# A change to a kernel

A Trainium2 kernel in Tile. Each change is traced through the code before it is run; then its result is given, and at the end why.

## The inputs

From the reference program:

~~~python
D_MODEL = 2048
BATCH = 1
SEQ = 256
DEPTH = 1
HEAD_DIM = 128
A_Q_HEADS = 8
A_KV_HEADS = 2
A_GROUP = A_Q_HEADS // A_KV_HEADS
A_HALF_WINDOW = 128
A_BLOCK = 128
B_PATTERNS = ((128, 1), (512, 4), (2048, 16))
B_N_GROUPS = len(B_PATTERNS)
B_HEADS_PER_GROUP = 4
B_HEADS = B_N_GROUPS * B_HEADS_PER_GROUP
B_BLOCK = 64
N_BUCKETS = 32
MAX_DISTANCE = 1024
N_BIAS_HEADS = A_Q_HEADS + B_HEADS
A_Q_W = A_Q_HEADS * HEAD_DIM
A_KV_W = A_KV_HEADS * HEAD_DIM
B_W = B_HEADS * HEAD_DIM
B_OUT_W = B_HEADS_PER_GROUP * HEAD_DIM
IN_PROJ_W = A_Q_W + 2 * A_KV_W + 3 * B_W + 2 * D_MODEL
D_FF = 11 * D_MODEL // 4
CONV_WIDTH = 3
PLE_DIM = 256
RMS_EPS = 1e-6
NEG_INF = -1e30
kernel_name = "hybrid_gated_window_dilated_encoder"
_drawn_inputs = setup_inputs
def setup_inputs(seed: int = 0) -> dict:
    key = jax.random.key(seed)
    ks = jax.random.split(key, 20)
    f32 = jnp.float32
    def nrm(k, shape, scale):
        return jax.random.normal(k, shape, f32) * scale
    def gain(k, shape):
        return 1.0 + 0.05 * jax.random.normal(k, shape, f32)
    return {
        "x": nrm(ks[0], (BATCH, SEQ, D_MODEL), 1.0),
        "p": nrm(ks[1], (DEPTH, BATCH, SEQ, PLE_DIM), 1.0),
        "rel_bias_table": nrm(ks[2], (N_BUCKETS, N_BIAS_HEADS), 0.5),
        "attn_norm": gain(ks[3], (DEPTH, D_MODEL)),
        "w_in": nrm(ks[4], (DEPTH, D_MODEL, IN_PROJ_W), D_MODEL ** -0.5),
        "sink_a": nrm(ks[5], (DEPTH, A_Q_HEADS), 0.5),
        "w_branch_a": nrm(ks[6], (DEPTH, A_Q_W, D_MODEL), A_Q_W ** -0.5),
        "w_branch_b": nrm(ks[7], (DEPTH, B_OUT_W, D_MODEL), B_OUT_W ** -0.5),
        "w_out": nrm(ks[8], (DEPTH, D_MODEL, D_MODEL), D_MODEL ** -0.5),
        "ffn_norm": gain(ks[9], (DEPTH, D_MODEL)),
        "w_ffn_gate": nrm(ks[10], (DEPTH, D_MODEL, D_FF), D_MODEL ** -0.5),
        "w_ffn_up": nrm(ks[11], (DEPTH, D_MODEL, D_FF), D_MODEL ** -0.5),
        "conv_w": nrm(ks[12], (DEPTH, CONV_WIDTH, D_FF), CONV_WIDTH ** -0.5),
        "conv_b": nrm(ks[13], (DEPTH, D_FF), 0.02),
        "w_ffn_down": nrm(ks[14], (DEPTH, D_FF, D_MODEL), D_FF ** -0.5),
        "ple_norm": gain(ks[15], (DEPTH, D_MODEL)),
        "w_ple_gate": nrm(ks[16], (DEPTH, D_MODEL, D_MODEL), D_MODEL ** -0.5),
        "w_ple_proj": nrm(ks[17], (DEPTH, PLE_DIM, D_MODEL), PLE_DIM ** -0.5),
        "final_norm": gain(ks[18], (D_MODEL,)),
    }
def setup_inputs(seed=0):
    import zlib
    import numpy as np
    out = dict(_drawn_inputs(seed))
    spreads = {}
    factors = {'attn_norm': 6.223, 'sink_a': 8.0, 'conv_b': 25.226, 'ple_norm': 54.928, 'ffn_norm': 6.725}
    for name, (base, spread) in spreads.items():
        noise = np.random.default_rng([zlib.crc32(name.encode()), seed]).standard_normal(out[name].shape)
        drawn = base * np.exp(spread * noise) if base else spread * noise
        out[name] = __import__('jax').numpy.asarray(drawn.astype(out[name].dtype))
    for name, factor in factors.items():
        out[name] = (out[name] * factor).astype(out[name].dtype)
    return out
~~~

## The kernel

This version passes the check below. Parts that the changes do not touch are left out, as marked.

~~~python
import math
from collections import deque
from contextlib import ExitStack
from functools import partial
import numpy as np
import concourse.bass as bass
import concourse.tile as tile
from concourse import mybir
from concourse._compat import with_exitstack
F32 = mybir.dt.float32
FR = mybir.dt.float32r
AF = mybir.ActivationFunctionType
ALU = mybir.AluOpType
AX = mybir.AxisListType
P = 128
T = 256
D = 2048
KC = D // P
HD = 128
QH, KVH = 8, 2
GRP = QH // KVH
HALF_A = 128
PATTERNS = ((128, 1), (512, 4), (2048, 16))
NG, HG = 3, 4
BH = NG * HG
NH = QH + BH
NBUCK = 32
MAXD = 1024
FF = 11 * D // 4
FC = FF // P
FHALF = FC // 2
EPS = 1e-6
NEG = -1e30
SCALE = HD ** -0.5
PIECE = 16
SUB = 8
AW = 3 * P
BW = T + 1
HALVES = [slice(t * P, (t + 1) * P) for t in range(2)]
TWINS = [slice(t, T, 2) for t in range(2)]
GELU_C = math.sqrt(2.0 / math.pi)
QA, KA, VA = 0, 8, 10
QB, KB, VB = 12, 24, 36
GA, GB = 48, 64
def _bucket(rel):
    half = NBUCK // 2
    exact = half // 2
    n = np.abs(rel)
    side = np.where(rel > 0, half, 0)
    nf = np.maximum(n, 1).astype(np.float64)
    large = exact + (np.log(nf / exact) / math.log(MAXD / exact) * (half - exact)).astype(np.int64)
    return side + np.where(n < exact, n, np.minimum(large, half - 1))
def _plan():
    def project(kind, i, n):
        jobs.append((kind, i, n))
    jobs = []
    for g in range(KVH):
        project("k", g, KA + g)
    for h in range(FIRST - KVH):
        project("q", h, QA + h)
    jobs.append(("v", (0, 1), (VA, VA + 1)))
    for h in range(FIRST - KVH, QH):
        project("q", h, QA + h)
    for j in range(HG):
        if j == 0:
            jobs.append(("v", tuple(KVH + i for i in range(HG)), tuple(VB + i for i in range(HG))))
        for g in range(NG):
            project("k", KVH + g * HG + j, KB + g * HG + j)
        if j % 2 == 0:
            far = [g * HG + j + i for i in range(2) for g in range(1, NG)]
            jobs.append(("v", tuple(KVH + i for i in far), tuple(VB + i for i in far)))
        for g in range(NG):
            project("q", QH + g * HG + j, QB + g * HG + j)
    return jobs
FIRST = 7
START = FIRST + 1
WARM = 8
JOINT = 4
LAG = 2
JOINED = 2
WIDE = 2 * T
_JOBS = _plan()
NA = len(_JOBS)
ALT = "ZsZZsZZs"
GATES = ("sssssYYs", "YsYYsYYs", "YsYYsYYs", "YsYYsYYs")
OUTS = ("ZsZZsZZs", "ZZsZZsZs")
DOWN = ("YYsYsYsYsYs", "ZsZZsZsZsZs")
ORDER = {"D1": (0, 2, 1, 3, 5, 4, 6, 7)}
def _ffn(half):
    jobs = []
    for f in range(FHALF + LAG):
        if f < FHALF:
            jobs.append(("g", half * FHALF + f))
        if f >= LAG:
            jobs.append(("u", half * FHALF + f - LAG))
    return jobs
def _pieces():
    pieces, stages = [], {}
    def blocks(stage, items):
        stages[stage] = range(len(pieces), len(pieces) + len(items) // PIECE)
        for i in range(0, len(items), PIECE):
            pieces.append(("f", items[i:i + PIECE]))
    def quads(stage, n0, n1, pattern, k0=0):
        stages[stage] = range(len(pieces), len(pieces) + len(pattern))
        for i, c in enumerate(pattern):
            pair = ORDER[stage][i] if stage in ORDER else i
            a, b = k0 + 2 * pair, k0 + 2 * pair + 1
            pieces.append((c, [(n1, a), (n1, b), (n0, a), (n0, b)] if c == "Z" else
                           [(n1, a), (n0, a), (n1, b), (n0, b)] if c == "Y" else
                           [(n0, a), (n1, a), (n1, b), (n0, b)]))
    def wide(stage, n, chunks):
        stages[stage] = range(len(pieces), len(pieces) + chunks // 4)
        for k in range(0, chunks, 4):
            pieces.append(("w", [(n, k + i) for i in range(4)]))
    a = [("w_in", k, j[2]) for k in range(KC) for j in _JOBS[:FIRST]]
    for _, _, n in _JOBS[FIRST:]:
        a += [("w_in", k, c) for k in range(KC) for c in (n if isinstance(n, tuple) else (n,))]
    blocks("A", a)
    for j in range(4):
        quads("B%d" % j, ("w_in", GA * P + j * WIDE), ("w_in", GB * P + j * WIDE), GATES[j])
        wide("ba%d" % j, ("w_branch_a", j * WIDE), QH)
        wide("bb%d" % j, ("w_branch_b", j * WIDE), HG)
    for s in range(2):
        quads("D%d" % s, ("w_out", 2 * s * WIDE), ("w_out", (2 * s + 1) * WIDE), OUTS[s])
    for half in range(2):
        names = {"g": "w_ffn_gate", "u": "w_ffn_up"}
        jobs = [(names[kind], f) for kind, f in _ffn(half)]
        joint = 0 if half else JOINT
        e = [(name, k, f) for k in range(KC) for name, f in jobs[:joint]]
        e += [(name, k, f) for name, f in jobs[joint:] for k in range(KC)]
        blocks("E%d" % half, e)
        for s in range(2):
            quads("F%d%d" % (half, s), ("w_ffn_down", 2 * s * WIDE), ("w_ffn_down", (2 * s + 1) * WIDE),
                  DOWN[half], half * FHALF)
    for s in range(2):
        stages["pp%d" % s] = [len(pieces)]
        n0, n1 = ("w_ple_proj", 2 * s * WIDE), ("w_ple_proj", (2 * s + 1) * WIDE)
        pieces.append(("s", [(n0, 0), (n1, 0), (n1, 1), (n0, 1)]))
    wide("G2", ("w_ple_gate", 2 * WIDE), KC)
    quads("G0", ("w_ple_gate", 0), ("w_ple_gate", WIDE), ALT)
    wide("G3", ("w_ple_gate", 3 * WIDE), KC)
    return pieces, stages
_PIECES, _STAGES = _pieces()
_NPIECES = len(_PIECES)
def _unit_list():
    units, of = [], []
    for p, (kind, _) in enumerate(_PIECES):
        if p == 0:
            cuts = [(a, b, b) for a, b in ((0, 1), (1, 4), (4, 7), (7, 11), (11, PIECE))]
        elif kind == "Z":
            cuts = [(0, 8, 0), (8, 16, 8), (8, 20, 20)]
        elif kind == "Y":
            cuts = [(0, 8, 0), (8, 16, 4), (4, 16, 16)]
        else:
            cuts = [(0, 8, 8), (8, PIECE, PIECE)]
        of.append(list(range(len(units), len(units) + len(cuts))))
        units += [(p, *cut) for cut in cuts]
    return units, of
_UNITS, _UNITS_OF = _unit_list()
_FBLOCKS = [(u, o) for p, (kind, _) in enumerate(_PIECES) if kind == "f" for u in _UNITS_OF[p]
            for o in range(_UNITS[u][2] - _UNITS[u][1])]
_LAST_OF = {u: o for u, o in _FBLOCKS}
_EARLY = [0] + list(np.cumsum([_LAST_OF[u] + 1 for u in range(40)]))
STORE = {"w": 40, "v": 16}
RAW = 64
@with_exitstack
def _encoder(ctx: ExitStack, tc, xt, pt, xrow, cols, gainrow, table, onehot, mask, ident_in, wts, out):
    nc = tc.nc
    const = ctx.enter_context(tc.tile_pool(name="const", bufs=1))
    wpool = ctx.enter_context(tc.tile_pool(name="wpool", bufs=1))
    big = ctx.enter_context(tc.tile_pool(name="big", bufs=1))
    dram = ctx.enter_context(tc.tile_pool(name="dram", bufs=1, space=bass.MemoryType.DRAM))
    ps = ctx.enter_context(tc.tile_pool(name="ps", bufs=1, space=bass.MemoryType.PSUM))
    sc = ctx.enter_context(tc.tile_pool(name="sc", bufs=2))
    BANK = {"M2": 0, "M3": 1, "M4": 2, "M1": 3, "M7": 4, "M5": 5, "M6": 6, "P22": 7}
    RING = {"acc": (0, 1, 2), "sp": (3, 4), "pt": (5, 6), "misc": (7,), "e": (0, 1, 2, 3, 5, 6, 4)}
    turns = {"acc": 1}
    def bank(which, *shape):
        if which in RING:
            n = turns.get(which, 0)
            turns[which] = n + 1
            which = RING[which][n % len(RING[which])]
        else:
            which = BANK[which]
        return ps.tile(list(shape) or [P, 2 * T], F32, name="bank", tag="b%d" % which, bufs=1)
    def view(a, offset, *dims):
        return bass.AP(tensor=a.tensor, offset=a.offset + offset, ap=[a.ap[0], *([step, n] for step, n in dims)])
    flat = big.tile([P, KC + KC * T], F32, name="x", tag="R1")
    x = flat[:, KC:].rearrange("p (k t) -> p k t", t=T)
    cl = const.tile([P, 3 * KC + 4 * FC + QH], F32, name="cl")
    nc.scalar.dma_start(flat[:, :KC + T], xt[:, :KC + T])
    ident = const.tile([P, P], F32, name="ident")
    ones = const.tile([P, P], F32, name="ones")
    nc.vector.memset(ones, 1.0)
    mhalf = const.tile([P, 4], F32, name="mhalf")
    nc.vector.memset(mhalf, -0.5)
    warm = const.tile([P, 4], F32, name="warm")
    nc.scalar.activation(warm, mhalf, AF.Tanh)
    idle = bank("misc", P, P)
    for _ in range(WARM):
        nc.tensor.matmul(idle, ones, ones, start=True, stop=True)
    def gain(i, n):
        n += (i - 1) * KC
        return cl[:, n:n + 1] if i else flat[:, KC + n:KC + n + 1]
    def tap(i, f):
        return cl[:, 3 * KC + i * FC + f:3 * KC + i * FC + f + 1]
    sinks = cl[:, 3 * KC + 4 * FC:]
    made, taken, raws, left_of = {}, {}, {}, {}
    state = {"unit": 0, "at": 0, "early": True, "load": 0}
    store, free, pending = {}, deque(), []
    rawt = wpool.tile([P, RAW * P], F32, name="raw")
    rawfree = deque(range(RAW))
    loads = []
    ahead, adding = {}, {}
    def extend(which, pool):
        store[which] = [pool.tile([P, STORE[which] * P], FR, name=which + half) for half in ("h", "l")]
        (pending if taken else free).extend((which, b) for b in range(STORE[which]))
    extend("w", wpool)
    def runs_of(blocks):
        runs = []
        for o, b in enumerate(blocks):
            which, b = b if isinstance(b, tuple) else ("raw", b)
            if runs and runs[-1][0] == which and runs[-1][1] + runs[-1][3] == b:
                runs[-1][3] += 1
            else:
                runs.append([which, b, o, 1])
        return runs
    def load(p, a, b, src):
        mine = raws.setdefault(p, [])
        assert len(mine) == a
        mine += [rawfree.popleft() for _ in range(b - a)]
        for _, at_, o, n in runs_of(mine[a:b]):
            nc.sync.dma_start(rawt[:, at_ * P:(at_ + n) * P], src[:, o * P:(o + n) * P])
    def feed():
        while state["load"] < len(loads):
            step = loads[state["load"]]
            if callable(step):
                step()
            else:
                p, a, b = step
                if len(rawfree) < b - a:
                    break
                kind = _PIECES[p][0]
                if kind in "ZY" and a in (0, 16):
                    assert adding[p] == 0
                    load(p, a, b, ahead[p][:, a // 16 * WIDE:][:, :WIDE])
                else:
                    load(p, a, b, wts[p][:, a * P:b * P])
            state["load"] += 1
    def sum_ahead(p):
        z = _PIECES[p][0] == "Z"
        ahead[p] = dram.tile([P, (1 + z) * WIDE], F32, name="ahead%d" % p)
        q = [wts[p][:, i * WIDE:(i + 1) * WIDE] for i in range(4)]
        three, two = ahead[p][:, :WIDE], ahead[p][:, z * WIDE:]
        steps = [(two, q[0], None), (two, q[1 + z], ALU.add)]
        if z:
            steps.append((three, two, ALU.bypass))
        steps.append((three, q[2 - z], ALU.add))
        adding[p] = len(steps)
        def step(dst, src, op):
            keep(nc.sync.dma_start(dst, src) if op is None else nc.gpsimd.dma_start(dst, src, accum_op=op))
            adding[p] -= 1
        return [partial(step, *e) for e in steps]
    def quarter(p, o, n=4):
        (_, at_, _, _), = runs_of(raws[p][o:o + n])
        return rawt[:, at_ * P:(at_ + n) * P]
    def sum_of_weights(p):
        three = quarter(p, 0)
        if _PIECES[p][0] == "Z":
            todo = [(8, ALU.subtract), (12, ALU.add)]
        else:
            todo = [(4, ALU.subtract), (8, ALU.subtract), (12, ALU.add)]
            if len(runs_of(raws[p][4:12])) == 1:
                q = quarter(p, 4, 8)
                nc.vector.tensor_tensor(q, view(three, 0, (0, 2), (1, WIDE)), q, op=ALU.subtract)
                todo = todo[2:]
        for o, op in todo:
            q = quarter(p, o)
            nc.vector.tensor_tensor(q, three, q, op=op)
    def part_of(u, o, n):
        runs, gone = made[u]
        which, b, first, size = next(r for r in runs if r[2] <= o < r[2] + r[3])
        assert gone <= o and o + n <= first + size
        a = (b + o - first) * P
        return [t[:, a:a + n * P] for t in store[which]]
# ... lines 286 to 306 left out
    def pump():
        while not state["early"] and state["unit"] < len(_UNITS):
            p, a, b, _ = _UNITS[state["unit"]]
            if len(free) < b - a:
                break
            produce()
    def weights(u, o, n=1):
        while state["unit"] <= u:
            produce()
        return part_of(u, o, n)
    def drop(u, n=None):
        n = n or len(taken[u])
        for _ in range(n):
            free.append(taken[u].popleft())
            if free[-1] == ("w", STORE["w"] - 1):
                free.extend(pending)
                pending.clear()
        made[u][1] += n
        if not taken[u]:
            del made[u], taken[u]
        pump()
    def block(acc, m, first, last):
        u, o = _FBLOCKS[state["at"]]
        hi, lo = weights(u, o)
        nc.tensor.matmul(acc, hi, m, start=first, stop=False, skip_group_check=True)
        nc.tensor.matmul(acc[:, T:], lo, m[:, :T], start=False, stop=last, skip_group_check=True)
        state["at"] += 1
        if o == _LAST_OF[u]:
            drop(u)
# ... lines 336 to 358 left out
    def products(i, moving, n, accs):
        def todo():
            for k in range(n):
                for acc in accs:
                    yield acc, k, moving(k), k == 0, k == n - 1
        blocks, end = todo(), state["at"] + n * len(accs)
        while state["at"] < end:
            unit_blocks(i, blocks)
        assert next(blocks, None) is None
    def product(i, moving, n, ring):
        acc = bank(ring)
        products(i, moving, n, [acc])
        return acc
# ... lines 372 to 390 left out
    def thirds(acc, stationary, w, first, last):
        (sh, sl), (wh, wl) = stationary, w
        nc.tensor.matmul(acc, sh, wh, start=first, stop=False)
        nc.tensor.matmul(acc, sh, wl, start=False, stop=False)
        nc.tensor.matmul(acc, sl, wh, start=False, stop=last)
    def part(m, t):
        return [m[:, c + t * P:c + (t + 1) * P] for c in (0, T)]
# ... lines 398 to 401 left out
        def acc(name):
            if name not in accs:
                accs[name] = bank(name)
                return accs[name], True
            return accs[name], False
# ... lines 407 to 410 left out
        def put(name, stationary, w):
            a, first = acc(name)
            left[name] -= 1
            thirds(a, stationary, w, first, left[name] == 0)
        def cut(u, i):
            return weights(u, 4 * i, 4)
# ... lines 417 to 467 left out
    def gather(acc, scale=1.0, u=None, keep=lambda ins: ins):
        t = sc.tile([P, T], F32, name="t")
        keep(nc.scalar.activation(t, acc[:, T:], AF.Copy, scale=scale))
        if u is None:
            u = sc.tile([P, T], F32, name="u")
        if scale == 1.0:
            nc.vector.tensor_tensor(u, acc[:, :T], t, op=ALU.add)
        else:
            nc.vector.scalar_tensor_tensor(u, acc[:, :T], scale, t, op0=ALU.mult, op1=ALU.add)
        return u
    def halves(dst, src):
        nc.scalar.activation(dst[:, :T], src, AF.Copy)
        nc.vector.tensor_tensor(dst[:, T:], src, dst[:, :T].bitcast(F32), op=ALU.subtract)
    def gained(dst, src, g):
        nc.scalar.activation(dst[:, :T], src, AF.Copy, scale=g)
        nc.vector.scalar_tensor_tensor(dst[:, T:], src, g, dst[:, :T].bitcast(F32),
                                       op0=ALU.mult, op1=ALU.subtract)
    def sums(total, columns):
        s = bank("misc", P, len(columns))
        for c, tokens in enumerate(columns):
            keep(nc.tensor.matmul(s[:, c:c + 1], total[:, tokens], ones[:, :1], start=True, stop=True))
        return s
    def root(s, n):
        v = sc.tile([P, n], F32, name="rv")
        nc.vector.tensor_scalar(v, s, 1.0 / D, EPS, op0=ALU.mult, op1=ALU.add)
        r = sc.tile([P, n], F32, name="rr", bufs=4)
        nc.gpsimd.tensor_tensor(r, v, mhalf[:, :n], op=ALU.pow)
        return r
    def diagonal(r):
        dg = sc.tile([P, T], F32, name="rdg", bufs=1)
        for t in range(2):
            nc.vector.tensor_scalar(dg[:, t * P:(t + 1) * P], ident, r[:, t:t + 1], None, op0=ALU.mult)
        return dg
    def spread(key, dg):
        b = bank("misc", P, T)
        nc.tensor.matmul(b, ones, dg, start=True, stop=True)
        rt[key] = sc.tile([P, T], F32, name="rms", bufs=1)
        nc.scalar.activation(rt[key], b, AF.Copy)
    def rms(i, total, key, columns=HALVES):
        def ask():
            rc[key] = root(sums(total, columns), len(columns))
            dg = diagonal(rc[key])
            at(i[1], spread, key, dg)
        at(i[0], ask)
    def spread_sums(pieces, slots):
        last = len(slots) - 10
        for e, p in enumerate(pieces):
            first = e * last // max(len(pieces) - 1, 1)
            for n, step in enumerate(sum_ahead(p)):
                at(slots[first + 3 * n], step)
    due, rt, rc, held = {}, {}, {}, {}
    def at(i, f, *a):
        due.setdefault(i, []).append((f, a))
    def run_due(*i):
        for f, a in due.pop(i, []):
            f(*a)
        if i[0] == "B0" and i[1] < 4:
            for k in range(2):
                run_due(NA + i[1], 2 * i[2] + k)
    att = ExitStack()
    ap_ = att.enter_context(tc.tile_pool(name="att", bufs=2))
    ya = big.tile([P, QH, 2 * T], FR, name="ya")
    yb = {}
    hs = big.tile([P, KC, 2 * T], FR, name="hs", tag="R0")
    tot = ap_.tile([P, T], F32, name="tot", bufs=1)
    oh = ap_.tile([NBUCK, 2 * T], F32, name="oh", tag="near", bufs=1)
    mk = ap_.tile([NH, 2 * T], F32, name="mk", tag="s1", bufs=2)
    tb = ap_.tile([NBUCK, NH], F32, name="tb", tag="k", bufs=7)
# ... lines 536 to 542 left out
    def load_tokens(a, b):
        nc.sync.dma_start(flat[:, KC + a * T:KC + b * T], xt[:, KC + a * T:KC + b * T])
# ... lines 545 to 555 left out
    squares = ap_.tile([P, 4, T], F32, name="squares", tag="s3", bufs=1)
    def square(c):
        q = ap_.tile([P, 4, T], F32, name="sq4", tag="v%d" % (2 + c % 2 * 2), bufs=1) if c else squares
        nc.scalar.activation(q, x[:, 4 * c:4 * c + 4, :], AF.Square)
        if c:
            nc.vector.tensor_tensor(squares, squares, q, op=ALU.add)
# ... lines 562 to 577 left out
    def first_gather(i):
        firsts[i] = gather(firsts[i], SCALE if _JOBS[i][0] == "q" else 1.0,
                           ap_.tile([P, T], F32, name="first", tag="k", bufs=7), keep)
# ... lines 581 to 590 left out
    rows = ap_.tile([NH, 2 * T], F32, name="rows", tag="s1", bufs=2)
    keep(nc.vector.tensor_tensor(rows, b, mk, op=ALU.add))
    hold = dram.tile([NH, 2 * T], F32, name="hold")
    nc.sync.dma_start(hold, rows)
    hb = big.tile([P, QH * AW + BH * BW], F32, name="hb", tag="R1")
    hba = hb[:, :QH * AW].rearrange("p (h c) -> p h c", c=AW)
    hbb = hb[:, QH * AW:QH * AW + BH * BW].rearrange("p (h c) -> p h c", c=BW)
    def bias(h0, n):
        if h0 < QH:
            dst, lines = hba[:, h0:h0 + n, :], [[1, P]]
        else:
            dst, lines = hbb[:, h0 - QH:h0 - QH + n, :], [[2, P]]
        nc.sync.dma_start(dst, bass.AP(tensor=hold.tensor, offset=hold.offset + h0 * 2 * T,
                                       ap=lines + [[2 * T, n], [1, dst.shape[-1]]]))
    def paired(a, back=False):
        return view(a, T - 1, (-1, P), (-P, 2)) if back else view(a, 0, (1, P), (P, 2))
    def pairs(a):
        return view(a, 0, (2, P), (1, 2))
    qs, ks, vs = {}, {}, {}
    def thrice(out, stationary, moving, first=True, last=True):
        (sh, sl), (mh, ml) = stationary, moving
        nc.tensor.matmul(out, sh, ml, start=first, stop=False, skip_group_check=True)
        nc.tensor.matmul(out, sl, mh, start=False, stop=False, skip_group_check=True)
        nc.tensor.matmul(out, sh, mh, start=False, stop=last, skip_group_check=True)
    def scores(heads, y):
        n = len(heads)
        wide = T if n == 1 else 2 * T
        s = ap_.tile([P, 2, wide], F32, name="s", tag="s%d" % n, bufs=2 if n == 1 else 1)
# ... lines 619 to 633 left out
        mx = ap_.tile([P, 2], F32, name="mx")
        nc.vector.tensor_reduce(mx, s, axis=AX.X, op=ALU.max)
        nm = ap_.tile([P, 2], F32, name="nm")
# ... lines 637 to 641 left out
        den = ap_.tile([P, 2], F32, name="den")
        for t in range(2):
            nc.scalar.activation(s[:, t, :], s[:, t, :], AF.Exp, bias=nm[:, t:t + 1], accum_out=den[:, t:t + 1])
        if n == 1:
            es = ap_.tile([P, 2], F32, name="es")
            nc.scalar.activation(es, nm, AF.Exp, bias=sk)
            nc.vector.tensor_tensor(den, den, es, op=ALU.add)
        rd = ap_.tile([P, 32], F32, name="rd")
# ... lines 650 to 653 left out
    def turn(s):
        n = s.shape[-1] // P
        near = ap_.tile([P, 2, 2, T], FR, name="near", bufs=1)
        far = ap_.tile([P, 2, T], F32, name="far", bufs=1) if n > 2 else None
# ... lines 658 to 663 left out
                nc.scalar.activation(far, p, AF.Copy)
            else:
                nc.scalar.activation(near[:, 0], p, AF.Copy)
                nc.vector.tensor_tensor(near[:, 1], p, near[:, 0].bitcast(F32), op=ALU.subtract)
        return near, far
    def values(w, heads, y):
        near, far = w
        o = bank(held.get("out", "misc"), P, T)
        for t in range(2):
            thrice(o, vs[heads[0][1]][t], [near[:, c, t, :] for c in range(2)], t == 0, t == 1 and len(heads) == 1)
        for g, (_, k) in enumerate(heads[1:]):
            for t in range(2):
                nc.tensor.matmul(o[:, t * P:(t + 1) * P], vs[k][1 - t], far[:, g, t * P:(t + 1) * P],
                                 start=False, stop=(g == len(heads) - 2), skip_group_check=True)
        if y >= QH:
            yb[y - QH] = big.tile([P, 2 * T], FR, name="yb", tag="yb%d" % (y - QH))
        row = ya[:, y] if y < QH else yb[y - QH]
        hi, lo = row[:, :T], row[:, T:]
        if len(heads) == 1:
            ov = o[:, ::-1]
        else:
            ov, hi, lo = paired(o, True), pairs(hi), pairs(lo)
        nc.scalar.activation(hi, ov, AF.Copy)
        nc.vector.tensor_tensor(lo, ov, hi.bitcast(F32), op=ALU.subtract)
    def attend(i, heads, y):
        def first():
            s = scores(heads, y)
            def second():
                w = turn(s)
                at((i + 3, 4), values, w, heads, y)
            at((i + 2, 11 if len(heads) == 1 else 12), second)
        at((i + 1, 9), first)
    def after(job, i, acc, u=None):
        kind, n = job[0], job[1]
        if kind == "v":
            near = n[0] < KVH + HG
            for e, h in enumerate(n):
                vs[h] = []
            w = len(n) * P
            if near:
                v = ap_.tile([P, 2, 2, w], FR, name="v", tag="v%d" % len(n), bufs=1)
            else:
                j = (n[0] - KVH) % HG
                v = [big.tile([P, 2, T], F32, name="vf", tag="yb%d" % (j + i)) for i in range(2)]
            for t in range(2):
                c = t if near else 2 + t
                a, r = acc[t][:, :w], rc[0][:, c:c + 1]
                if near:
                    nc.scalar.activation(v[:, t, 0], a, AF.Copy, scale=r)
                    nc.vector.scalar_tensor_tensor(v[:, t, 1], a, r, v[:, t, 0].bitcast(F32),
                                                   op0=ALU.mult, op1=ALU.subtract)
                else:
                    for i in range(2):
                        nc.scalar.activation(v[i][:, t], a[:, i * T:(i + 1) * T], AF.Copy, scale=r)
                for e, h in enumerate(n):
                    c = slice(e * P, (e + 1) * P)
                    vs[h].append((v[:, t, 0, c], v[:, t, 1, c]) if near else
                                 v[e // 2][:, t, e % 2 * P:(e % 2 + 1) * P])
            return
        u = u or gather(acc, SCALE if kind == "q" else 1.0)
        near = n < (QH if kind == "q" else KVH) + HG
        if near:
            r = ap_.tile([P, 2 * T], FR, name=kind + "f", bufs=4 if kind == "q" else 2)
            nc.vector.tensor_tensor(u, u, rt[0], op=ALU.mult)
            if kind == "k":
                halves(r, u)
            elif n < QH:
                halves(r, u[:, ::-1])
            else:
                for c in (0, T):
                    o = paired(r[:, c:c + T], True)
                    if c == 0:
                        nc.scalar.activation(o, pairs(u), AF.Copy)
                    else:
                        nc.vector.tensor_tensor(o, pairs(u), paired(r.bitcast(F32), True), op=ALU.subtract)
        else:
            r = ap_.tile([P, T], F32, name=kind, bufs=4 if kind == "q" else 7)
            nc.vector.tensor_tensor(paired(r, kind == "q"), pairs(u), pairs(rt[0]), op=ALU.mult)
        if kind == "k":
            ks[n] = r
            return
        qs[n] = r
        if n < QH:
            attend(max(i, n + START), [(n, n // GRP)], n)
        elif (n - QH) // HG == NG - 1:
            j = (n - QH) % HG
            attend(i, [(QH + g * HG + j, KVH + g * HG + j) for g in range(NG)], QH + j)
    def summed(*stages):
        return [p for stage in stages for p in _STAGES[stage] if _PIECES[p][0] in "ZY"]
    slots = [(i, k) for i in range(FIRST + 1, NA)
             for k in (range(0, KC, KC // len(_JOBS[i][1])) if _JOBS[i][0] == "v" else (0,))]
    spread_sums(summed("B0", "B1", "B2", "B3", "D0"), slots)
    spread_sums(summed("D1"), [("B%d" % j, i, 0) for j in range(4) for i in range(8)])
    for i, job in enumerate(_JOBS):
        kind, n = job[:2]
        if i < FIRST:
            if i >= 2:
                first_gather(i)
            continue
        if i == FIRST:
            rms([(FIRST, 4), (FIRST, 10)], tot, 0, HALVES + TWINS)
            for c, (h0, h) in enumerate([(0, 4), (4, 4), (8, 4), (12, 4), (16, 4)]):
                at(((FIRST, 8), (START + 1, 8), (START + 3, 8), (START + 5, 8), (START + 7, 8))[c], bias, h0, h)
        if kind == "v":
            acc = value_product(i, n[0] >= KVH + HG, len(n))
        else:
            acc = product(i, lambda k: hs[:, k, :], KC, "acc")
        if i == FIRST:
            for e in range(FIRST):
                late = max(e - KVH, 0)
                at((START + late, 5 if late else 13), after, _JOBS[e], START, None, firsts[e])
            at((START, 13), after, job, START, acc)
        else:
            after(job, i, acc)
    held["out"] = "M1"
    cut = [slice(n * WIDE, (n + 1) * WIDE) for n in range(4)]
    def open_tok():
        att.close()
        held["tok"] = ctx.enter_context(tc.tile_pool(name="tok", bufs=1))
        extend("v", held["tok"])
    def outputs():
        held["c"] = [held["tok"].tile([P, 2 * WIDE], F32, name="c", tag="c%d" % (t + 1)) for t in range(2)]
        return held["c"]
    def row_sums(stage, last, finish):
        names = ("M2", "M3", "M4", "P22")
        def first():
            c = outputs()
            a = held["accs"]
            nc.scalar.activation(c[0][:, cut[0]], a["M1"], AF.Copy)
            nc.vector.tensor_tensor(c[0][:, cut[1]], c[0][:, cut[0]], a["M6"], op=ALU.subtract)
            nc.vector.tensor_tensor(c[1][:, cut[0]], a["M7"], c[0][:, cut[1]], op=ALU.add)
            nc.vector.tensor_tensor(c[0][:, cut[1]], a["M5"], c[0][:, cut[1]], op=ALU.subtract)
            nc.vector.tensor_tensor(c[1][:, cut[1]], a["M5"], c[1][:, cut[0]], op=ALU.subtract)
        def end(t, n):
            finish(t, n, held["accs"][names[2 * t + n]])
        at((stage, last, 0), first)
        for t in range(2):
            for n in range(2):
                at((stage, last, 2 * (2 * t + n + 1)), end, t, n)
    def quads(stage, moving, combos, finish):
        last = len(_STAGES[stage]) - 1
        row_sums(stage, last, finish)
        quad_stage(stage, moving, combos)
        run_due(stage, last, 8)
    def sums_of(u, tag, s=None):
        tok = held["tok"]
        f = tok.tile([P, 4, P], F32, name="cmb")
        x11, x21, x12, x22 = (u[:, k, t * P:(t + 1) * P] for k in range(2) for t in range(2))
        nc.vector.tensor_tensor(f[:, 0], x21, x22, op=ALU.subtract)
        nc.vector.tensor_tensor(f[:, 2], x11, x21, op=ALU.subtract)
        nc.vector.tensor_tensor(f[:, 1], x11, f[:, 0], op=ALU.subtract)
        nc.vector.tensor_tensor(f[:, 3], x12, f[:, 1], op=ALU.subtract)
        if s is None:
            s = tok.tile([P, 2, 4, P], FR, name="S", tag="S%d" % tag if tag < 5 else "act2")
        nc.scalar.activation(s[:, 0], f, AF.Copy)
        nc.vector.tensor_tensor(s[:, 1], f, s[:, 0].bitcast(F32), op=ALU.subtract)
        return s
    combos, ends = {}, {}
    def combine(key, m, pair, tag):
        u = held["tok"].tile([P, 2, T], F32, name="pair", bufs=2)
        both = m[:, 2 * pair:2 * pair + 2].bitcast(F32)
        nc.vector.tensor_tensor(u, both[:, :, :T], both[:, :, T:], op=ALU.add)
        combos[key, pair] = sums_of(u, tag)
    def turn_back(which, pair, dst, src, scale):
        p = bank(which, P, 2, T)
        for k in range(2):
            for t in range(2):
                nc.tensor.transpose(p[:, k, t * P:(t + 1) * P], src(t)[:, k * P:(k + 1) * P], ident)
        if scale is None:
            d = dst[:, 2 * pair:2 * pair + 2]
            nc.scalar.activation(d[:, :, :T], p, AF.Copy, scale=0.5)
            nc.vector.scalar_tensor_tensor(d[:, :, T:], p, 0.5, d[:, :, :T].bitcast(F32),
                                           op0=ALU.mult, op1=ALU.subtract)
        else:
            for k in range(2):
                gained(dst[:, 2 * pair + k, :], p[:, k], gain(scale, 2 * pair + k))
    def merged_pair(which, pair, c):
        turn_back(which, pair, held["merged"], lambda t: c[t][:, pair % 2 * T:(pair % 2 + 1) * T], None)
    def merged_turns(stage, j, c):
        for i, when in enumerate(((stage, 0, 3), (stage, 1, 1))):
            at(when, merged_pair, "P22", 2 * j + i, c)
    def halved(r):
        h = sc.tile([P, 2], F32, name="rh", bufs=1)
        nc.vector.tensor_scalar(h, r[:, :2], 0.5, None, op0=ALU.mult)
        return h
    at(("B0", 3, 0), open_tok)
    for i, when, tag in ((5, (3, 6), 2), (6, (4, 5), 3), (0, (5, 5), 0), (2, (6, 5), 1), (3, (7, 2), 5)):
        at(("B0", *when), combine, "hs", hs, i, tag)
    rh = halved(rc[0])
    def load_rows(n):
        if n == 0:
            held["rows"] = big.tile([P, 2, D], F32, name="xr", tag="ya")
        keep(nc.sync.dma_start(held["rows"][:, :, cut[n]], xrow[:, :, cut[n]]))
    for n in range(2):
        at(("bb3", 0, 4 * n), load_rows, n)
    for j in range(4):
        def gated(t, n, a):
            c = held["c"][t][:, cut[n]]
            nc.vector.tensor_tensor(c, a, c, op=ALU.add)
            a = c
            nc.scalar.activation(c, a, AF.Tanh, scale=rh[:, t:t + 1])
        if j == 1:
            at(("ba1", 0, 0), combine, "merged", held["merged"], 0, 4)
        if j == 3:
            at(("B3", 2, 4), combine, "merged", held["merged"], 2, 0)
            at(("B3", 4, 4), combine, "merged", held["merged"], 3, 1)
            at(("B3", 7, 4), combine, "merged", held["merged"], 5, 5)
        quads("B%d" % j, lambda k: hs[:, k, :], lambda i: combos["hs", i], gated)
        if j == 0:
            held["merged"] = big.tile([P, KC, 2 * T], FR, name="merged", tag="R1")
        c = held["c"]
        for half, (stage, y, names) in enumerate((("ba%d" % j, lambda k: ya[:, k, :], ("M1", "M6")), ("bb%d" % j, yb.get, ("M7", "M5")))):
            accs = wide_stage(stage, y, names)
            for t in range(2):
                m = c[t][:, cut[half]]
                nc.vector.scalar_tensor_tensor(m, m, 1.0, accs[t], op0=ALU.add, op1=ALU.mult)
                if half:
                    nc.vector.tensor_tensor(c[t][:, cut[0]], c[t][:, cut[0]], m, op=ALU.add)
        merged_turns("B%d" % (j + 1) if j < 3 else "D0", j, c)
    xr = held["rows"]
    def residual(stage, s, moving, key, square):
        wide = slice(2 * s * WIDE, 2 * (s + 1) * WIDE)
        def finish(t, n, a):
            r = xr[:, t, cut[2 * s + n]]
            nc.vector.tensor_tensor(r, r, a, op=ALU.add)
            if n:
                nc.vector.tensor_tensor(xr[:, t, wide], xr[:, t, wide], held["c"][t], op=ALU.add)
            if n and square:
                nc.scalar.activation(held["c"][t], xr[:, t, wide], AF.Square,
                                     accum_out=held["ssq"][:, s, t:t + 1])
        quads(stage, moving, lambda i: combos[key, i], finish)
    def rows_pair(which, pair, dst, scale):
        turn_back(which, pair, dst, lambda t: xr[:, t, pair * T:(pair + 1) * T], scale)
    def rows_root():
        q = sc.tile([P, 2], F32, name="rs", bufs=1)
        nc.vector.tensor_tensor(q, held["ssq"][:, 0], held["ssq"][:, 1], op=ALU.add)
        return root(q, 2)
    for n in range(2):
        at(("D0", n, 0), load_rows, 2 + n)
    at(("D0", 2, 4), combine, "merged", held["merged"], 6, 2)
    held["ssq"] = sc.tile([P, 2, 2], F32, name="ssq", bufs=1)
    residual("D0", 0, lambda k: held["merged"][:, k, :], "merged", True)
    hf = big.tile([P, KC, 2 * T], FR, name="hf", tag="R0")
    for pair, when in enumerate((("D1", 0, 6), ("D1", 1, 3))):
        at(when, rows_pair, "P22", pair, hf, 1)
    residual("D1", 1, lambda k: held["merged"][:, k, :], "merged", True)
    for pair, (k, which) in enumerate(((0, "M2"), (1, "M3"), (2, "M4"), (4, "P22"), (5, "M2"), (8, "M3"))):
        at(("E0", k), rows_pair, which, 2 + pair, hf, 1)
    def norm_columns():
        at(("E0", 13), spread, 1, diagonal(rows_root()))
    at(("E0", 8), norm_columns)
    def activation_row(k):
        place = held["act"][k % FHALF // 2]
        return place[k % 2] if isinstance(place, list) else place[:, k % 2, :]
    def places(half):
        tok, found = held["tok"], {}
        seven = [i for i, c in enumerate(DOWN[half]) if c != "s"]
        eight = [i for i, c in enumerate(DOWN[half]) if c == "s"]
        act = big.tile([P, 2 * D * 2], FR, name="act", tag="R1")
        at_ = 0
        for i in seven[2:]:
            d = act[:, at_:at_ + 14 * P].rearrange("p (c b t) -> p c b t", c=2, t=P)
            found[i] = lambda d=d: (d[:, :, :3], d[:, :, 3:])
            at_ += 14 * P
        for i in eight[:-4]:
            d = act[:, at_:at_ + 4 * T].rearrange("p (k t) -> p k t", k=2)
            found[i] = lambda d=d: d
            at_ += 4 * T
        assert at_ <= 4 * D
        for j, i in enumerate(seven[:2]):
            found[i] = lambda j=j: (tok.tile([P, 2, 3, P], FR, name="ends", tag="S%d" % (2 + j)),
                                    tok.tile([P, 2, 4, P], FR, name="S", tag="S%d" % j))
        for j, i in enumerate(eight[-4:]):
            if j < 2:
                found[i] = lambda j=j: [big.tile([P, 2 * T], FR, name="act1", tag="yb%d" % (2 * j + k)) for k in range(2)]
            else:
                found[i] = lambda j=j: tok.tile([P, 2, 2 * T], FR, name="act1", tag=("S4", "act2")[j - 2])
        return found
    def both(a):
        return view(a, 0, (0, 2), (1, T))
    def mlp(kind, n, acc):
        tok, k = held["tok"], n % 2
        if kind == "g":
            if k == 0:
                held["gate"] = tok.tile([P, 2, 2, T], F32, name="gw", tag="c%d" % (n // 2 % 2 + 1))
            g, c = (held["gate"][:, i] for i in range(2))
            gather(acc, u=g[:, k])
            if k == 0:
                return
            nc.vector.tensor_tensor(g, g, both(rt[1]), op=ALU.mult)
            for i in range(2):
                f = n - 1 + i
                nc.scalar.activation(c[:, i], g[:, i], AF.Identity, scale=tap(1, f), bias=tap(3, f))
                nc.vector.scalar_tensor_tensor(c[:, i, 1:], g[:, i, :-1], tap(0, f), c[:, i, 1:],
                                               op0=ALU.mult, op1=ALU.add)
                nc.vector.scalar_tensor_tensor(c[:, i, :-1], g[:, i, 1:], tap(2, f), c[:, i, :-1],
                                               op0=ALU.mult, op1=ALU.add)
            nc.scalar.activation(g, c, AF.Square, scale=math.sqrt(0.044715))
            nc.vector.scalar_tensor_tensor(g, g, 1.0, c, op0=ALU.add, op1=ALU.mult)
            nc.scalar.activation(g, g, AF.Tanh, scale=GELU_C)
            nc.vector.scalar_tensor_tensor(c, g, 1.0, c, op0=ALU.add, op1=ALU.mult)
            held["gelu", n] = c
        else:
            if k == 0:
                held["pair"] = tok.tile([P, 2, T], F32, name="pair", bufs=2)
            u = held["pair"]
            gather(acc, u=u[:, k])
            if k == 0:
                return
            nc.vector.scalar_tensor_tensor(u, u, 0.5, both(rt[1]), op0=ALU.mult, op1=ALU.mult)
            nc.vector.tensor_tensor(u, u, held.pop(("gelu", n)), op=ALU.mult)
            pair = n % FHALF // 2
            place = held["act"][pair] = held["places"][pair]()
            if isinstance(place, list):
                for i in range(2):
                    halves(place[i], u[:, i])
                return
            if DOWN[half][pair] == "s":
                nc.scalar.activation(place[:, :, :T], u, AF.Copy)
                nc.vector.tensor_tensor(place[:, :, T:], u, place[:, :, :T].bitcast(F32), op=ALU.subtract)
                return
            x, y = place
            for b, k, t0, t1 in ((0, 0, 0, P), (1, 1, 0, T)):
                o = x[:, :, b:b + (t1 - t0) // P]
                v = u[:, k, t0:t1].rearrange("p (b t) -> p b t", t=P)
                nc.scalar.activation(o[:, 0], v, AF.Copy)
                nc.vector.tensor_tensor(o[:, 1], v, o[:, 0].bitcast(F32), op=ALU.subtract)
            combos["act", pair] = sums_of(u, None, y)
            for j in range(2):
                ends["F%d%d" % (half, j), pair] = [(x[:, 0, b], x[:, 1, b]) for b in range(3)]
    ph_, pl_ = [], []
    def load_last():
        held["pr"] = held["tok"].tile([P, 2, T], F32, name="pair", bufs=2)
        keep(nc.sync.dma_start(held["pr"], pt))
    def split_last():
        for k in range(2):
            ph_.append(sc.tile([P, T], FR, name="t"))
            pl_.append(sc.tile([P, T], FR, name="u"))
            nc.scalar.activation(ph_[k], held["pr"][:, k], AF.Copy)
            nc.vector.tensor_tensor(pl_[k], held["pr"][:, k], ph_[k].bitcast(F32), op=ALU.subtract)
    for half in range(2):
        held["act"], held["places"] = {}, places(half)
        jobs = _ffn(half)
        joint = 0 if half else JOINT
        stage = "E%d" % half
        accs = [bank(which) for which in ("M1", "M5", "M6", "M7")[:joint]]
        if joint:
            products(stage, lambda k: hf[:, k, :], KC, accs)
        for (kind, n), a in zip(jobs, accs):
            mlp(kind, n, a)
        turns["e"] = 5 if half else 2
        spread_sums(summed("F10", "F11") + summed("G0")[3:] if half else summed("F00", "F01") + summed("G0")[:3],
                    [(stage, i, 0) for i in range(1, len(jobs) - joint)])
        for i, (kind, n) in enumerate(jobs[joint:]):
            run_due(stage, i, 0)
            mlp(kind, n, product(stage, lambda k: hf[:, k, :], KC, "e"))
        if half:
            at(("F10", 2, 0), load_last)
            at(("F10", 9, 0), split_last)
            held["ssq"] = sc.tile([P, 2, 2], F32, name="ssq", bufs=1)
        residual("F%d0" % half, 0, activation_row, "act", half)
        if half:
            pl = big.tile([P, KC, 2 * T], FR, name="pl", tag="R0")
            for pair, when in enumerate((("F11", 0, 6), ("F11", 1, 2), ("F11", 1, 5), ("F11", 2, 1))):
                at(when, rows_pair, "P22", pair, pl, 2)
            at(("F11", 2, 4), combine, "pl", pl, 0, 0)
            at(("F11", 4, 4), combine, "pl", pl, 2, 1)
        residual("F%d1" % half, 1, activation_row, "act", half)
    last = big.tile([P, 6 * 2 * WIDE], F32, name="last", tag="R1")
    ph = last[:, :2 * D].rearrange("p (t c) -> p t c", t=2)
    gains = last[:, 2 * D:]
    at(("G2", 0, 0), lambda: keep(nc.sync.dma_start(gains, gainrow)))
    for pair, which in enumerate(("M2", "M3", "M4", "P22")):
        at(("pp0", 0, 4 + pair), rows_pair, which, 4 + pair, pl, 2)
    def ple_root():
        held["rp"] = halved(rows_root())
    at(("pp1", 0, 0), ple_root)
    at(("pp1", 0, 4), combine, "pl", pl, 3, 2)
    at(("G2", 0, 2), combine, "pl", pl, 5, 3)
    at(("G2", 1, 2), combine, "pl", pl, 6, 4)
    names = ("M1", "M6", "M7", "M5")
    class Rows:
        def __init__(self, k):
            self.k = k
        def __getitem__(self, i):
            c = i[1]
            h = (ph_, pl_)[c.start >= T][self.k]
            return h[:, c.start % T:c.start % T + P]
    for s in range(2):
        def project(t, n, a):
            nc.scalar.activation(ph[:, t, cut[2 * s + n]], a, AF.Copy, scale=0.5)
        for e in range(4):
            at(("pp%d" % s, 0, 2 * e + 2), lambda e: project(e // 2, e % 2, held["accs"][names[e]]), e)
        quad_stage("pp%d" % s, Rows, tags=names)
        run_due("pp%d" % s, 0, 8)
    ssq = sc.tile([P, 2, 5], F32, name="ssq3", bufs=1)
    def ple(t, n, a, c):
        r = xr[:, t, cut[n]]
        nc.scalar.activation(c, a, AF.Tanh, scale=held["rp"][:, t:t + 1])
        nc.vector.scalar_tensor_tensor(c, c, 1.0, ph[:, t, cut[n]], op0=ALU.add, op1=ALU.mult)
        nc.vector.tensor_tensor(r, r, c, op=ALU.add)
        nc.scalar.activation(c, r, AF.Square, accum_out=ssq[:, t, n:n + 1])
        nc.vector.tensor_tensor(r, r, gains[:, cut[n]], op=ALU.mult)
    def first_rows(t, n, a):
        c = held["c"][t][:, cut[n]]
        nc.vector.tensor_tensor(c, a, c, op=ALU.add)
        ple(t, n, c, c)
    c = outputs()
    for a, t in zip(wide_stage("G2", lambda k: pl[:, k, :], ("M2", "M4")), range(2)):
        ple(t, 2, a, c[t][:, cut[0]])
    quads("G0", lambda k: pl[:, k, :], lambda i: combos["pl", i], first_rows)
    c = outputs()
    accs = wide_stage("G3", lambda k: pl[:, k, :], ("M5", "M6"), 2)
    known = sc.tile([P, 2], F32, name="known", bufs=1)
    nc.vector.tensor_reduce(known, ssq[:, :, :3], axis=AX.X, op=ALU.add)
    nc.vector.tensor_scalar(known, known, D * EPS, None, op0=ALU.add)
    for t in range(2):
# ... lines 1081 to 1087 left out
        v = sc.tile([P, 1], F32, name="v3")
        nc.vector.tensor_tensor(known[:, t:t + 1], known[:, t:t + 1], ssq[:, t, 3:4], op=ALU.add)
        nc.vector.tensor_scalar(v, ssq[:, t, 4:], known[:, t:t + 1], 1.0 / D, op0=ALU.add, op1=ALU.mult)
        r = sc.tile([P, 1], F32, name="r3")
# ... lines 1092 to 1101 left out
def _layout(inputs):
# ... lines 1103 to 1106 left out
    for i, (kind, items) in enumerate(_PIECES):
# ... lines 1108 to 1111 left out
        wts[i] = np.concatenate(cols, axis=1)
    feats = lambda a: np.asarray(a).reshape(-1, P).T
    xt = np.asarray(inputs["x"])[0].T.reshape(KC, P, T).transpose(1, 0, 2)
    xt = np.concatenate([feats(inputs["attn_norm"][0]), xt.reshape(P, KC * T)], axis=1)
# ... lines 1116 to 1135 left out
def kernel(**inputs):
# ... lines 1137 to 1140 left out
    for name, a in _layout(inputs).items():
        a = np.ascontiguousarray(a)
        arrays[f"in_{name}"] = a
        args.append(nc.dram_tensor(f"in_{name}", a.shape, mybir.dt.from_np(a.dtype), kind="ExternalInput").ap())
    args.append(nc.dram_tensor("out_0", (P, 2, D), F32, kind="ExternalOutput").ap())
# ... lines 1146 to 1151 left out
~~~

## The check

Each version is built for the chip and then run in the instruction-level simulator with its race detector on. The run must end, and the outputs must be finite and agree with the reference within bounds. A version can fail by a data race, a semaphore race, a deadlock, NaN or inf, wrong values, a read of memory that it has not written, or a refusal by the build. The simulator fills memory that was never written with NaN and refuses most reads of bytes that still belong to an earlier tile. Tile gives a tile its slot at its first write; tiles of one tag take their slots in the order in which the code first writes them, while other ready work may be reordered; a deadlock over slots is found when the kernel is built. The race detector takes semaphore waits and drains, with what follows from them, as order. Queue order serves between TensorE's matmuls and transposes, except in the row-tile case below; on another engine it does not order a compute instruction's write after an earlier compute instruction's read, whatever the distance. It also counts as data races, when nothing orders them, two engines on one PSUM bank and 32-partition quadrant, reads included; two matmuls from different row tiles of one tiling mode into one bank and quadrant; and two Pool instructions in which different Q7 cores both read or both write the same 16 partitions, the cores being counted from each operand's start partition. A wait on an engine's compute instruction covers its earlier compute instructions. Most reads of SBUF or PSUM bytes last written under another tensor's name are refused, padding included.

## Change 1, to the kernel above

~~~diff
--- before.py
+++ after.py
@@ -856,6 +856,8 @@
         keep(nc.sync.dma_start(held["rows"][:, :, cut[n]], xrow[:, :, cut[n]]))
     for n in range(2):
         at(("bb3", 0, 4 * n), load_rows, n)
+    in_order = lambda *engines: tc.manual_schedule(engines={getattr(mybir.EngineType, e) for e in engines})
+    ordered = ctx.enter_context(ExitStack())
     for j in range(4):
         def gated(t, n, a):
             c = held["c"][t][:, cut[n]]
@@ -863,6 +865,7 @@
             a = c
             nc.scalar.activation(c, a, AF.Tanh, scale=rh[:, t:t + 1])
         if j == 1:
+            ordered.enter_context(in_order("PE"))
             at(("ba1", 0, 0), combine, "merged", held["merged"], 0, 4)
         if j == 3:
             at(("B3", 2, 4), combine, "merged", held["merged"], 2, 0)
~~~

### Trace

1. Hunk 1 defines `in_order`, a lambda over `tc.manual_schedule(engines=...)`, and `ordered`, an `ExitStack` entered in `ctx`. Hunk 2, at `j == 1`, runs `ordered.enter_context(in_order("PE"))`. No buffer, bank, tag, shape or index changes. What changes is the freedom to reorder TensorE instructions from B1's tracing to the end.

2. Scope. `ordered` is never closed explicitly, so it lasts until `ctx` unwinds. `open_tok` runs at `("B0", 3, 0)`: it closes `att` before the new context opens and enters `tok` in `ctx` above `ordered`. Unwinding pops `tok` first and then `ordered`, and the base pools come later. The names `in_order` and `ordered` are written before they are read. The builder's exact handling of `manual_schedule` is not printed; its evident meaning is that the listed engine keeps code order.

3. Data races. No wait is removed and Tile still derives dependencies from accesses. A stricter PE order adds no unordered pair.

4. What fixed order can break is a PE instruction that waits for a slot held by a tile whose remaining PE accesses come later in code. Reordering resolves such a wait; fixed order makes it a cycle. The candidates are PSUM tags with `bufs=1` and SBUF tags whose tiles PE reads.

5. SBUF, B3: the combination of hs pair 0 (tag S0) is read at piece 0 and S0 is replaced at `("B3", 2, 4)`. S1 (pair 2) is read at piece 2 and replaced at (4,4). act2 (pair 3) is read at piece 3 and replaced at (7,4). S2 (pair 5) is replaced at `("D0", 2, 4)`. Every PE read precedes its successor in code. `xr` in tag ya is loaded at bb3, after ba3 has read `ya`. These close.

6. PSUM: which pieces hold bank 7? `"P22": 7`, and `row_sums` finishes (t=1, n=1) from P22. `first` builds c[1][cut 1] from M1, M6, M7 and M5, the complete Winograd expression for that quadrant, so P22 carries only the plain "s" products. `held["out"] = "M1"` before B0 agrees: B0 starts `sssss`, and attention output leaves "misc", also bank 7, just there. quad_stage is left out, so the exact slot inside an s piece where P22 opens is not visible.

7. Transposes in P22 during quad stages. B1 to B3 and D0 use (0,3) and (1,1). B1's `YsYYsYYs` has its first s at piece 1, and (1,1) is near its start. Whether P22 opens before slot 1 depends on hidden code. D1's are at (0,6) and (1,3); `OUTS[1]` is `ZZsZZsZs`, whose first s is piece 2, so P22 is still unopened there.

8. F11: the pattern is `DOWN[1] = "ZsZZsZsZsZs"`, with s at 1, 4, 6, 8 and 10. The turns are at `("F11", 0, 6), ("F11", 1, 2), ("F11", 1, 5), ("F11", 2, 1)`, all with `"P22"`. The fourth runs inside piece 2, after all of piece 1. Is the P22 accumulator open by then? Piece 1 is an s piece, so by step 6 its (t=1, n=1) products have written it, whatever the slot order within the piece. The `acc(name)` helper keeps one bank tile per name, and `left[name]` closes it only after the last contribution, in piece 10.

9. Follow that tile. At (2,1), `turn_back` calls `bank("P22", P, 2, T)`, a new tile of tag b7 with `bufs=1`. Its first write is `nc.tensor.transpose`. The slot belongs to the F11 accumulator, which is released after `end(1, 1)` at (10, 8). That read needs the s matmuls of pieces 4, 6, 8 and 10, all later in code on PE than the transpose.

10. Before the change this is no cycle. The transposes read `xr[:, t, 3*T:4*T]`, columns 768 to 1023, finished by F10. Their result, `pl` pair 3, is first used by `combine` at `("pp1", 0, 4)`. The scheduler may therefore issue the later matmuls first and let the transposes follow once bank 7 is free. `residual("F11", 1, ...)` needs nothing from `pl`.

11. After the change PE keeps code order: matmuls of pieces 4 to 10 wait behind the transpose, the transpose waits for bank 7, bank 7 waits for `end`, and `end` waits for those matmuls. The cycle is independent of timing. The third turn, at (1,5), may meet the same cycle earlier if P22 opens before slot 5.

12. Other banks: E0 turns use M2, M3, M4 and P22, while the joint products hold M1, M5, M6 and M7. The later e-ring products are short. pp0 uses `tags=names` M1, M6, M7 and M5, apart from its turns in M2, M3, M4 and P22. No second cycle is seen.

13. Weighing: the F11 cycle is certain if the manual schedule holds PE to code order, and it is met while the kernel is built, before any simulated value. The remaining doubt is the hidden `quad_stage` and the builder's meaning of the call. The forecast is a deadlock over the slot of bank 7.

Verdict before the run: it deadlocks (chance of passing: 12 in 100).

### Result

The version deadlocked.

~~~text
DeadlockException: Deadlock detected!
Tile bank_10946 (needed by I-10947, InstMatmult from kernel.py::831) is waiting for a slot of tag 'b7' of pool 'ps' (bufs=1); all of that tag's slots are held by bank_10934.
If the tiles on a line above must be live at the same time, raise bufs= for their tag or give some of them another tag.
  line 1149, in kernel: with tile.TileContext(nc) as tc:
~~~

## Trying a fix

Steps 9 and 11 found this cycle. Line 831 is the transpose in `turn_back`: I-10947 needs bank_10946 of tag `b7`, `bufs=1`. bank_10934 is likely F11's P22 accumulator, opened in piece 1. The third and fourth turns must precede that opening in code.

~~~diff
--- before.py
+++ after.py
@@ -1028,5 +1028,5 @@
         if half:
             pl = big.tile([P, KC, 2 * T], FR, name="pl", tag="R0")
-            for pair, when in enumerate((("F11", 0, 6), ("F11", 1, 2), ("F11", 1, 5), ("F11", 2, 1))):
+            for pair, when in enumerate((("F11", 0, 1), ("F11", 0, 3), ("F11", 0, 6), ("F11", 1, 1))):
                 at(when, rows_pair, "P22", pair, pl, 2)
             at(("F11", 2, 4), combine, "pl", pl, 0, 0)
~~~

All four turns now stand before P22's first plain product; D0 has the same Z, s start and already turns at (1,1). Their `xr` columns are final after F10, and both `combine` calls still follow. TensorE still keeps code order, and the bank count stays as it is. The risks are left-out `quad_stage` slots, especially (0,1) of a Z piece, and a later cycle that this one hid; neither shows in printed lines, so a pass is likely. Chance of passing: 86 in 100.

The patched version passed the check.

The run confirms that placing the turns earlier removes the cycle; nothing ran on a chip. The patch cures the fault and keeps TensorE's fixed order, giving up only the later placing of the turns. "must precede that opening" is too strong for the fourth: `pl` pair 3 is first used at `("pp1", 0, 4)`, so it could follow the release. That the third came too late, and where the slots fall, were inferences, because `quad_stage` is left out.

## Why change 1 failed

The rule is that a single slot stays held from its tile's first write until its last access, read or write, has finished. Under fixed TensorE order, once that tile is open, no TensorE first write of another tile in the slot may stand in code before the matmuls which that reader needs. It comes from `bufs=1` in `bank` and the slot rule in the check. Before the change, the fourth turn's transposes could be scheduled after the accumulator's release, since `pl` pair 3 is needed late.

On a chip. The build stops while the instructions are being ordered, so no program exists and nothing reaches a chip.

The trace in hindsight. Steps 8 to 11 decided it, and they hold.

Steps 6 and 7 left open where within an s piece `P22` opens, because `quad_stage` is left out. The patched version keeps turns at (1,1) in B1 and D0 and adds one in F11, each in the stage's first s piece. It passes, so the opening likely comes after the callbacks due at slot 1. The failing run bears out that the manual schedule holds TensorE to code order. The message points to the third turn, at (1,5), as the first one stuck. The names `bank_10934` and `bank_10946` leave room for eleven instructions between them, if the numbers follow code order. An s piece lists `(n1, a)` before `(n1, b)` and `(n0, b)`, and `thirds` issues three matmuls per product, so at least fifteen matmuls should separate the opening of `P22` from the fourth turn. This stays an inference, since the patch moved the third and fourth together and `quad_stage` is left out. The fourth turn would meet the same cycle. No second fault showed.

To carry over. When a change fixes TensorE to code order, list for each single-slot PSUM tag every tile's first write in code order, and check that no TensorE first write falls between another tile's first write and the matmuls its release depends on. Deferred callbacks that borrow an accumulator's bank need their slot compared with the piece that opens it.
